# A change to a kernel

A Trainium2 kernel in raw Bass. Each change is traced through the code before it is run; then its result is given, and at the end why.

## The inputs

From the reference program:

~~~python
D_MODEL = 1024
BATCH = 1
SEQ = 512
DEPTH = 1
EPS = 1e-6
NEG = -1e30
A_HEADS = 8
A_KV_HEADS = 2
A_HEAD_DIM = 64
WINDOW = 128
BLOCK = 128
N_BUCKETS = 32
MAX_DISTANCE = 128
B_HEADS = 8
Q_LORA = 384
KV_LORA = 256
NOPE_DIM = 64
ROPE_DIM = 32
V_DIM = 64
ROPE_THETA = 10000.0
A_WIDTH = A_HEADS * A_HEAD_DIM
B_WIDTH = B_HEADS * V_DIM
MIX_WIDTH = A_WIDTH + B_WIDTH
IN_SPLITS = (A_WIDTH, A_KV_HEADS * A_HEAD_DIM, A_KV_HEADS * A_HEAD_DIM, Q_LORA, KV_LORA, ROPE_DIM)
IN_WIDTH = sum(IN_SPLITS)
N_EXPERTS = 16
EXPERT_FF = 1024
CAPACITY_FACTOR = 2
GRID_W = 64
CTX_LEN = 256
N_MIXERS = 2
A_HEADS_2 = 4
A_DK = 128
A_DV = 256
N_DIR = 2
CHUNK = 64
D_FF = 2816
A_PROJ = 2 * A_HEADS_2 * A_DK + A_HEADS_2 * A_DV + D_MODEL + 2 * N_DIR * A_HEADS_2
N_A = sum(1 for i in range(DEPTH) if i % N_MIXERS == 0)
N_B = DEPTH - N_A
_drawn_inputs = setup_inputs
def setup_inputs(seed=0):
    out = dict(first_inputs(seed))
    for name, value in second_inputs(seed + 1).items():
        if name != "x":
            out[name + "_2"] = value
    return out
def setup_inputs(seed=0):
    import zlib
    import numpy as np
    out = dict(_drawn_inputs(seed))
    spreads = {}
    factors = {'a_sink': 8.0,
     'b_mod_2': 3.183,
     'g_mix_2': 3.853,
     'g_ffn_2': 5.35,
     'a_head_gain_2': 8.0,
     'f_b_conv_2': 8.0}
    for name, (base, spread) in spreads.items():
        noise = np.random.default_rng([zlib.crc32(name.encode()), seed]).standard_normal(out[name].shape)
        drawn = base * np.exp(spread * noise) if base else spread * noise
        out[name] = __import__('jax').numpy.asarray(drawn.astype(out[name].dtype))
    for name, factor in factors.items():
        out[name] = (out[name] * factor).astype(out[name].dtype)
    return out
~~~

## The kernel

This version passes the check below. Parts that the changes do not touch are left out, as marked.

~~~python
from contextlib import ExitStack
import math
import numpy as np
import concourse.bass as bass
from concourse import mybir
F32 = mybir.dt.float32
F32R = mybir.dt.float32r
ALU = mybir.AluOpType
ACT = mybir.ActivationFunctionType
AX = mybir.AxisListType
P = 128
S = 512
D = 1024
NT = S // P
KD = D // P
HALF = 512
AH, AKV, AD = 8, 2, 64
CQ, CKV, ROPE, NOPE, VD = 384, 256, 32, 64, 64
BH, BW = 8, 96
# ... lines 20 to 22 left out
NEXP, CAP, PAIRS = 16, 64, 8
# ... lines 24 to 27 left out
CTXN = 256
NCT = CTXN // P
# ... lines 30 to 33 left out
SLOT = 2048
RINGN = 14
NCHUNK = 24 * PAIRS
RING = 0
# ... lines 38 to 40 left out
T16 = 33280
Z = 37376
QKV = 43136
SPARE = 51328
WORDS = 53190
SHARED = {
    "pe_front": "pe_ln1 pe_vec pe_bvec pe_vec2 pe_xT pe_z pe_T",
# ... lines 48 to 54 stand in the diff
    "pe_mlstm": "pe_cb pe_Ms pe_Mt pe_Mo pe_yT pe_w2",
    "pe_ffn": "pe_hF pe_up pe_dn",
    "act_stats": "ssq1 rs1s sqBq sqBk st2s sqA sqG rO2 ssq2 rs2s ssq3 rs3s rsAs rsMs ssq4 rs4s ssq5 rs5s",
# ... lines 58 to 60 left out
    "act_router": "h2T_a h2hi lge affT",
# ... lines 62 to 68 left out
    "dve_window": "As negA esA0 Aden Arec Ap ptA_d sumA",
    "dve_latent": "qb_d kv_d kr0 krr_t krr qkn qrr_t qk mc gcols sumG gate_row ql_b kl_b negB Brec Bp",
# ... lines 71 to 78 stand in the diff
SEM_OF = {step: name for name, steps in SHARED.items() for step in steps.split()}
class Marks:
# ... lines 81 to 88 left out
    def inc(self, name, key=0, by=1):
        shared = SEM_OF.get(name, name)
        self.count[shared] = self.count.get(shared, 0) + by
        self.here[name, key] = self.count[shared]
        return self.sem(name), by
    def at(self, name, key=0):
        return self.sem(name), self.value(name, key)
# ... lines 96 to 100 left out
def constants():
    ident = np.eye(P, dtype=np.float32)
# ... lines 103 to 117 left out
    return np.ascontiguousarray(np.concatenate([ident, slot, slotc, *rot], axis=1)), \
        np.ascontiguousarray(np.concatenate([hot, outside], axis=1))
C_LN1, C_CQ, C_CKV, C_OA, C_OB, C_GMIX, C_GFFN, C_BMOD, C_C, C_CC = 0, 8, 11, 13, 17, 21, 29, 37, 85, 93
# ... lines 121 to 126 stand in the diff
        M = Marks(nc, ctx, known)
        inc, at = M.inc, M.at
        base = -(-nc.sbuf_base // 32) * 32
        SB = ctx.enter_context(nc.sbuf_tensor("sb", [P, WORDS], F32))
        def place(name, off, n, dtype):
            return nc.alloc_sbuf_tensor_at(name, [P, n], dtype, offset=base + 4 * off)
        R_LOW = place("r_low", 0, 12288, F32R)
        R_MID = place("r_mid", 12288, 12288, F32R)
# ... lines 135 to 139 left out
        PS = ctx.enter_context(nc.psum_tensor("ps", [P, 8 * HALF], F32))
        def sb(off, *shape):
            n = int(np.prod(shape))
            v = SB[:, off:off + n]
            if len(shape) == 2:
                return v.rearrange("p (a b) -> p a b", a=shape[0])
            if len(shape) == 3:
                return v.rearrange("p (a b c) -> p a b c", a=shape[0], b=shape[1])
            return v
        def view(v, *shape):
            return v.rearrange("p (a b) -> p a b", a=shape[0])
        def bank(b, n=HALF):
            return PS[:, b * HALF:b * HALF + n]
# ... lines 153 to 157 left out
        ident, slot_row, slot_col, cosT, sinT = small(P), small(CAP), small(1), small(4, 16), small(4, 16)
# ... lines 159 to 168 left out
        ssq, rs = small(16), small(16)
# ... lines 170 to 173 left out
        mc = small(2, 48)
        gs1, gs2, gsc = small(8), small(8), small(8)
# ... lines 176 to 179 left out
        wg = view(place("gate_weights", where[0], KD * 16, F32)[:, :], KD)
        where[0] += KD * 16
        sm4 = small(8)
        aff = small(NT, 16)
# ... lines 184 to 209 left out
        bias = sb(QKV + 4096, AH, 384)
# ... lines 211 to 233 left out
        SLOT_AT = [RING + SLOT * n for n in range(12)] + [T16, T16 + SLOT]
# ... lines 235 to 242 left out
        yehi = place("r_yehi", YEHI, D, F32R)
        yelo = place("r_yelo", YE, D, F32R)
# ... lines 245 to 247 left out
        GT = place("r_gt", SPARE, S, F32R)
        sil = sb(SPARE + 512, S)
        onehot = view(place("r_onehot", SPARE + 1024, NT * P, F32R)[:, :], NT)
# ... lines 251 to 257 stand in the diff
        cn_hi = place("r_cnh", QKV + 6912, ALLN, F32R)[0:36, :]
        cn_lo = place("r_cnl", QKV + 6144, ALLN, F32R)[0:36, :]
        ident_r = place("r_id", QKV + 7680, 40, F32R)[0:36, :]
        gates = sb(Z, 5, ALLN)
        osig = sb(Z, NT, D)
        xs = sb(T16, NT, D)
        ym = sb(T16, NT, D)
# ... lines 265 to 280 left out
        PROJ = [("k", 0), ("k", 1), ("q", 0), ("q", 1)] + [("v", j) for j in range(4)] + [("o", j) for j in range(4)]
# ... lines 282 to 287 left out
        def proj_end(n):
            kind, j = PROJ[n]
            return {"k": ("pe_kc", 2 * j + 1), "q": ("pe_ql", 2 * j + 1), "v": ("pe_v", (j, 5)), "o": ("pe_o", (j, 3))}[kind]
        hT_hi = [R_H[:, k * S:(k + 1) * S] for k in range(KD)]
        hT_lo, hT_x = ([place(f"r_h{n}{k}", T16 + k * S, S, dt)[:, :] for k in range(KD)] for n, dt in (("l", F32R), ("x", F32)))
        hcT_hi = [R_H[:, 4096 + k * CTXN:4096 + (k + 1) * CTXN] for k in range(KD)]
        hcT_lo, hcT_x = ([place(f"r_c{n}{k}", (12288 + 11264, T16 + 7936)[k // 4] + k % 4 * CTXN, CTXN, dt)[:, :] for k in range(KD)]
                         for n, dt in (("l", F32R), ("x", F32)))
        wg_hi, wg_lo = (view(R_MID[:, 4096 + i * D:4096 + (i + 1) * D], KD) for i in range(2))
        yT_hi = [R_MID[:, k * S:(k + 1) * S] for k in range(KD)]
        yT_lo = [R_MID[:, 4096 + k * S:4096 + (k + 1) * S] for k in range(KD)]
        wo2_raw = [RAW[:, i * 4096:(i + 1) * 4096] for i in range(2)]
# ... lines 300 to 302 left out
        PIECES = [("up", j) for j in range(6)] + [("down", j) for j in range(3)] \
# ... lines 304 to 311 left out
        def piece_end(q):
            kind, j = PIECES[q]
# ... lines 314 to 325 left out
        bank_of = {}
        EXPERT_ORDER = [("g", 0), ("u", 0), ("g", 1), ("u", 1), ("y", 0), ("y", 1)]
        @block.tensor
        def _(pe):
# ... lines 330 to 336 left out
            def nb(key, *freed_by, banks=8):
                b = turn[0] % banks
                turn[0] += 1
                bank_of[key] = claim(b, *freed_by)
                return b
# ... lines 342 to 349 left out
            for t in range(NT):
                pe.wait_ge(*at(f"x_in{t}"))
                half, odd = divmod(t, 2)
                for k in range(KD):
# ... lines 354 to 356 left out
                    tr = pe.transpose(bank(b)[:, (k % 2) * 256 + odd * P:(k % 2) * 256 + (odd + 1) * P],
# ... lines 358 to 387 left out
            for j in range(10):
                freed = ("qT_" + "da"[j % 2], j) if j < 4 else ("kz", 3) if j == 4 else ("cT", j - 5)
                b = nb(("T", j), freed)
                for t in range(NT):
# ... lines 392 to 396 left out
                    tr = pe.transpose(bank(b)[:, t * P:(t + 1) * P], src, ident)
# ... lines 398 to 428 left out
            for b in range(8):
# ... lines 430 to 436 left out
                for i in range(4):
                    x = nb(("At", b, i), ("ptA_" + "da"[i % 2], (b, i)), banks=5)
                    pe.wait_ge(*at("Ap", (b, i)))
                    for kk in range(nk):
                        tr = pe.transpose(bank(x)[:, kk * P:(kk + 1) * P], pA[:, 4 * (b % 2) + i, kk * P:(kk + 1) * P], ident)
# ... lines 442 to 471 left out
            def turn_mod():
                for r in range(3):
                    x = nb(("mc", r), ("mc", r))
                    pe.wait_ge(*at("modrow", r))
                    for q in range(4):
                        tr = pe.transpose(bank(x)[:, q * P:(q + 1) * P], modrow[:, r, q * P:(q + 1) * P], ident)
                    tr.then_inc(*inc("pe_mc", r))
            def b_heads(h, banks=8):
                for j, src in enumerate((qb, kb)):
                    x = nb(("bT", h, j), (("ql_b", "kl_b")[j], h), banks=banks)
                    for t in range(NT):
                        tr = pe.transpose(PS[0:BW, x * HALF + t * P:x * HALF + (t + 1) * P], src[:, t, h * BW:(h + 1) * BW], ident)
# ... lines 484 to 516 left out
            for u in range(32):
# ... lines 518 to 521 left out
                for kk in range(NT):
                    tr = pe.transpose(bank(x)[:, kk * P:(kk + 1) * P], pB[u % 4][:, kk * P:(kk + 1) * P], ident)
# ... lines 524 to 533 left out
            def out_product(t, part):
                for hf in range(2):
                    x = nb(("wo", t, part, hf), ("x1", (t, part, hf)), banks=7)
                    for k in range(4 * part, 4 * part + 4):
# ... lines 538 to 543 stand in the diff
                    pe.wait_ge(*at("h2", (t, kh)))
                    for k in range(4):
                        tr = pe.transpose(bank(x)[:, k * P:(k + 1) * P], h2[:, t, (4 * kh + k) * P:(4 * kh + k + 1) * P], ident)
                    tr.then_inc(*inc("pe_h2T", (t, kh)))
            def logits(t):
                pe.wait_ge(*at("h2T_d", t))
                pe.wait_ge(*at("h2T_a", t))
                for k in range(KD):
                    mm = pe.matmul(PS[:, 7 * HALF + 16 * t:7 * HALF + 16 * (t + 1)], h2T[:, t % 2, k, :], wr[:, k, :],
                                   start=(k == 0), stop=(k == KD - 1))
                mm.then_inc(*inc("pe_lg", t))
# ... lines 555 to 560 stand in the diff
                    pe.wait_ge(*at("oTb", 7))
# ... lines 562 to 565 left out
                out_product(t, 1)
                if t:
# ... lines 568 to 578 stand in the diff
                tr = pe.transpose(bank(x)[:, t * 16:(t + 1) * 16], posr.bitcast(F32)[:, t * P:(t + 1) * P], ident[0:16, 0:16])
            tr.then_inc(*inc("pe_posT"))
# ... lines 581 to 596 left out
            def turn_xe(i):
                pe.wait_ge(*at("x_xe_d", i))
                pe.wait_ge(*at("x_xe_a", i))
                for j in range(2):
                    claim(6 + j, ("x_xT_" + "da"[j], i))
                    for q in range(4):
                        c, odd = divmod(4 * j + q, 2)
                        tr = pe.transpose(bank(6 + j)[:, q * P:(q + 1) * P], xe[:, 256 * c + odd:256 * (c + 1):2], ident)
                    tr.then_inc(*inc("x_pe_xT", (i, j)))
            def turn_act(i, e):
                claim(3, ("x_aT", (i, e)))
                pe.wait_ge(*at("x_act", (i, e)))
                for fb in range(4):
                    c, odd = divmod(fb, 2)
                    tr = pe.transpose(bank(3)[:, fb * P:(fb + 1) * P], act[:, 256 * c + odd:256 * (c + 1):2], ident)
# ... lines 612 to 676 left out
            for t in range(NT):
                pe.wait_ge(*at("xs", t))
                if t == NT - 1:
                    pe.wait_ge(*at("xn_a"))
                for k in range(KD):
                    x = nb(("hT", k), ("hT", k)) if t == 0 else bank_of["hT", k]
                    tr = pe.transpose(bank(x)[:, t * P:(t + 1) * P], xn[:, t, k * P:(k + 1) * P], ident)
                    if t == NT - 1:
# ... lines 685 to 696 stand in the diff
                row = ident_r[:, 32 * d + h:32 * d + h + 1].broadcast_to([36, P])
                for part in (cn_hi, cn_lo):
                    pe.matmul(PS[:, 6 * HALF + 256:7 * HALF], row, part[:, 0:CTXN], start=(part is cn_hi), stop=(part is cn_lo))
                for part in (cn_hi, cn_lo):
                    mm = pe.matmul(bank(7), row, part[:, CTXN:ALLN], start=(part is cn_hi), stop=(part is cn_lo))
                mm.then_inc(*inc("pe_cb", (h, d)))
            for m_, (kind, j) in enumerate(PROJ):
                pe.wait_ge(*at("plo", m_))
                w_h, w_l = view(p_hi(m_), KD), view(p_lo(m_), KD)
                if kind in "kq":
                    for (hi, lo, n), name in ((lat, kind + "l"), (con, "kc"))[0:2 if kind == "k" else 1]:
                        if m_ == 0 and name == "kc":
                            gate_rows(*con, "gc", "hcT_h", ("hcT_l", "hcT_l"))
                        for h in (2 * j, 2 * j + 1):
                            c = slice(h % 2 * P, (h % 2 + 1) * P)
                            x = nb((name, h), (name, h))
                            for k in range(KD):
# ... lines 714 to 720 stand in the diff
                        c = slice(t * P, (t + 1) * P)
                        mm = split_product(bank(x, 256), hi[k][:, c], lo[k][:, c], w_h[:, k, :], w_l[:, k, :], k == 0, k == KD - 1)
                    mm.then_inc(*inc("pe_" + kind, (j, tt)))
                if (kind, j) == ("o", 2):
# ... lines 725 to 727 left out
                if (kind, j) == ("v", 3):
                    x = nb("mcol", ("mcol", 0), ("floor", 0))
                    pe.wait_ge(*at("Mn", "last"))
                    for n in range(NT):
                        for i in range(2):
                            tr = pe.transpose(bank(x)[:, (2 * n + i) * 36:(2 * n + i + 1) * 36], Mn[0:36, i, n * P:(n + 1) * P],
                                              ident[0:36, 0:36])
                    tr.then_inc(*inc("pe_mcol"))
            def m_scores(u):
# ... lines 737 to 741 left out
                pe.matmul(bank(b + 1), qTm[:, h, n * P:(n + 1) * P], kTm[:, h, CTXN:ALLN], start=True, stop=True).then_inc(*inc("pe_Ms", u))
            def m_values(u):
# ... lines 744 to 748 left out
                for j in range(6):
                    mm = pe.matmul(bank(x, MDV), ptM[:, u % 2, j * P:(j + 1) * P], vm[:, j, h * MDV:(h + 1) * MDV],
                                   start=(j == 0), stop=(j == 5))
                mm.then_inc(*inc("pe_Mo", u))
# ... lines 753 to 758 stand in the diff
            m_scores(1)
            for u in range(16):
# ... lines 761 to 769 left out
                for j in range(6):
                    tr = pe.transpose(bank(4 + j // 3)[:, (j % 3) * P:(j % 3 + 1) * P], dw[u % 3][:, 0, j * P:(j + 1) * P], ident)
# ... lines 772 to 778 left out
            for k in range(KD):
                pe.wait_ge(*at("yn", int(k >= 6)))
                x = nb(("yT", k), ("yT_l", k))
                for t in range(NT):
                    tr = pe.transpose(bank(x)[:, t * P:(t + 1) * P], ym[:, t, k * P:(k + 1) * P], ident)
# ... lines 784 to 812 left out
            for t in range(NT):
                pe.wait_ge(*at("xf", t))
                for k in range(KD):
                    x = nb(("hF", k), ("hF_d", k)) if t == 0 else bank_of["hF", k]
                    tr = pe.transpose(bank(x)[:, t * P:(t + 1) * P], xs[:, t, k * P:(k + 1) * P], ident)
# ... lines 818 to 872 left out
        def _(eng):
            act_ = nc.scalar.activation
            def copy(o, i_, scale=1.0, bias=0.0):
                return act_(o, i_, ACT.Identity, bias=bias, scale=scale)
# ... lines 877 to 953 left out
            for n in range(4):
                g, e = divmod(n, 2)
                copy(kz[64 * e:64 * e + 64, g, :], bank(bank_of["T", 4])[64 * g:64 * g + 64, :],
                     scale=col2[64 * g:64 * g + 64, C_AK:C_AK + 1]).then_inc(*inc("kz", n))
# ... lines 958 to 966 left out
            for b in range(8):
# ... lines 968 to 981 left out
                for e in range(2):
                    a = copy(oT[:, 2 * g + e, n * P:(n + 1) * P], bank(bank_of["Ao", b])[:, e * P:(e + 1) * P],
                             scale=col1[:, C_OA + 2 * g + e:C_OA + 2 * g + e + 1])
# ... lines 985 to 1015 left out
            def b_exp(u):
# ... lines 1017 to 1019 left out
                act_(pB[u % 4], bank(bank_of["Bs", u]), ACT.Exp, bias=negB[:, u:u + 1],
                     accum_out=sumB[:, u:u + 1]).then_inc(*inc("Be", u))
            def b_out(g):
# ... lines 1023 to 1027 left out
                copy(oT[:, 4 + g // 2, g % 2 * 256:(g % 2 + 1) * 256], bank(bank_of["Bo", g], 256),
                     scale=col1[:, C_OB + g // 2:C_OB + g // 2 + 1]).then_inc(*inc("oTb", g))
# ... lines 1030 to 1051 left out
            act_(rO, rO, ACT.Sqrt).then_inc(*inc("rO2"))
            def h2_evac(t):
                eng.wait_ge(*at("pe_h2T", (t, 1)))
                if t >= 2:
                    eng.wait_ge(*at("pe_lg", t - 2))
# ... lines 1057 to 1075 stand in the diff
            def x_cols(i):
                eng.wait_ge(*at("x_pe_xT", (i, 1)))
                copy(xeT[:, 4:8, :], bank(7).rearrange("p (k q) -> p k q", k=4)).then_inc(*inc("x_xT_a", i))
            def y_rows(i, e):
                eng.wait_ge(*at("x_used", 24 * i + 16 + 4 * e + 3))
                b = 1 + e
                copy(ye[64 * e:64 * e + 64, 0:HALF], PS[0:64, b * HALF:(b + 1) * HALF]).then_inc(*inc("x_ye_a", (i, e)))
            x_rows(0)
            x_cols(0)
            for i in range(PAIRS):
# ... lines 1086 to 1103 left out
                copy(yehi[:, :], ye, scale=gcol[:, i % 2:i % 2 + 1]).then_inc(*inc("x_yhi", i))
# ... lines 1105 to 1108 left out
                copy(p_hi(n), p_raw(n)).then_inc(*inc("phi", n))
            round_proj(0)
# ... lines 1111 to 1141 stand in the diff
                    eng.wait_ge(*at("pe_cb", (h, d)))
                    copy(cb[h % 2][:, d, :], PS[:, 6 * HALF + 256:8 * HALF]).then_inc(*inc("cb", (h, d)))
# ... lines 1144 to 1160 left out
            for n, (kind, j) in enumerate(PROJ):
                if n + 2 < len(PROJ):
                    round_proj(n + 2)
                if kind == "k":
                    for h in (2 * j, 2 * j + 1):
                        eng.wait_ge(*at("pe_kl", h))
                        copy(kTm[:, h, CTXN:ALLN], bank(bank_of["kl", h]), scale=MDK ** -0.5).then_inc(*inc("kl", h))
                    for h in (2 * j, 2 * j + 1):
                        eng.wait_ge(*at("pe_kc", h))
                        copy(kTm[:, h, 0:CTXN], bank(bank_of["kc", h], CTXN), scale=MDK ** -0.5).then_inc(*inc("kc", h))
                if n == 0:
                    eng.wait_ge(*at("gabs"))
                    act_(gates[0:36, 2, :], gates[0:36, 2, :], ACT.Exp, scale=-1.0).then_inc(*inc("gexp"))
# ... lines 1174 to 1180 stand in the diff
                    eng.wait_ge(*at("pe_mcol"))
                    cols = bank(bank_of["mcol"], 288).rearrange("p (n j r) -> p n j r", j=2, r=36)
                    for d in range(2):
                        a = act_(floor[:, :, d, :], cols[:, :, 1, 32 * d:32 * d + 4], ACT.Exp, scale=-1.0)
                    a.then_inc(*inc("floor"))
                    eng.wait_ge(*at("cn", "last"))
                    copy(ident_r[:, 0:36], ident[0:36, 0:36])
                    copy(cn_hi, cn[0:36, :]).then_inc(*inc("cnh"))
                if kind == "o":
                    for t in range(NT):
                        eng.wait_ge(*at("pe_o", (j, t)))
# ... lines 1192 to 1261 left out
            for q, (kind, j) in enumerate(PIECES):
# ... lines 1263 to 1266 left out
                for f in (2 * j, 2 * j + 1) if kind == "up" else ():
# ... lines 1268 to 1272 left out
                    copy(conv[:, f % 3, :], bank(bank_of["gate", f]), scale=col2[:, C_CONV + NF + f:C_CONV + NF + f + 1],
                         bias=col2[:, C_BCONV + f:C_BCONV + f + 1]).then_inc(*inc("cv1", f))
# ... lines 1275 to 1285 left out
        def _(eng):
            ve = nc.vector
            def mean_eps(o, i_, n):
                return ve.tensor_scalar(o, i_, 1.0 / n, EPS, ALU.mult, ALU.add)
# ... lines 1290 to 1498 left out
            for t in range(NT):
                c = slice(4 + t, 5 + t)
                for part in range(2):
                    for hf in range(2):
                        o = x_res[:, t, hf * HALF:(hf + 1) * HALF]
                        if part:
                            eng.wait_ge(*at("x1", (t, 0, hf)))
                        eng.wait_ge(*at("pe_wo", (t, part, hf)))
                        ve.scalar_tensor_tensor(o, bank(bank_of["wo", t, part, hf]), rO[:, 4 * part + t:4 * part + t + 1], o,
                                                ALU.mult, ALU.add).then_inc(*inc("x1", (t, part, hf)))
                        if part and hf == 0:
                            eng.wait_ge(*at("ssq2", (t, 0)))
                            mean_eps(rs[:, c], ssq[:, 4 + 2 * t:5 + 2 * t], D).then_inc(*inc("rs2h", t))
# ... lines 1512 to 1517 stand in the diff
                eng.wait_ge(*at("rs2s", t))
                ve.reciprocal(rs[:, c], rs[:, c]).then_inc(*inc("rs2", t))
                eng.wait_ge(*at("rs2", t))
                for hf in range(2):
                    s_ = slice(hf * HALF, (hf + 1) * HALF)
                    ve.scalar_tensor_tensor(h2[:, t, s_], x_res[:, t, s_], rs[:, c], g2row[:, s_], ALU.mult, ALU.mult).then_inc(*inc("h2", (t, hf)))
# ... lines 1524 to 1534 left out
            ve.tensor_tensor(aff, tmp64, sm4[:, 4:8].unsqueeze(2).broadcast_to([P, NT, 16]), ALU.mult).then_inc(*inc("aff"))
# ... lines 1536 to 1621 left out
            def xn_rows(t):
                eng.wait_ge(*at("rs3s", t))
                ve.reciprocal(rs[:, 8 + t:9 + t], rs[:, 8 + t:9 + t]).then_inc(*inc("rs3", t))
                eng.wait_ge(*at("rs3", t))
                n = HALF if t == NT - 1 else D
                ve.tensor_scalar(xn[:, t, 0:n], x_res[:, t, 0:n], rs[:, 8 + t:9 + t], None, ALU.mult).then_inc(*inc("xs", t))
            def rest_of_proj(n):
                eng.wait_ge(*at("phi", n))
                ve.tensor_tensor(p_lo(n), p_raw(n), p_hi(n).bitcast(F32), ALU.subtract).then_inc(*inc("plo", n))
            rest_of_proj(0)
            rest_of_wg()
            for n in range(8):
# ... lines 1634 to 1641 stand in the diff
                    rs3_mean(n // 2 - 1)
            xn_rows(2)
            rs3_mean(3)
            xn_rows(3)
            for k in range(KD):
                eng.wait_ge(*at("pe_hT", k))
                ve.tensor_scalar(hT_x[k], bank(bank_of["hT", k]), gs1[:, k:k + 1], mc[:, 0, k:k + 1], ALU.mult, ALU.add).then_inc(*inc("hT", k))
                if k >= 2 and k % 2 == 0:
                    eng.wait_ge(*at("hT_h", k - 1))
# ... lines 1651 to 1658 stand in the diff
                x = bank_of[name] * HALF
                for q in range(4):
                    d = q % 2
                    src = PS[32 * q:32 * q + 4, x:x + n]
                    dst = gates[32 * d:32 * d + 4, q // 2, lo:lo + n]
                    a = ve.tensor_scalar(dst, src[:, ::-1] if d else src, col2[32 * q:32 * q + 4, C_BG:C_BG + 1], None, ALU.add)
# ... lines 1665 to 1673 stand in the diff
            eng.wait_ge(*at("gl"))
            ve.scalar_tensor_tensor(TM, LF, -1.0, LF, ALU.mult, ALU.max).then_inc(*inc("gabs"))
            eng.wait_ge(*at("gln"))
            ve.scalar_tensor_tensor(LF, LF, 0.0, TM, ALU.min, ALU.subtract).then_inc(*inc("lf"))
            eng.wait_ge(*at("lf"))
            one_row = ones[0:36, 0:1].broadcast_to([36, ALLN])
            ve.tensor_tensor_scan(BC, one_row, LF, 0.0, ALU.mult, ALU.add).then_inc(*inc("bc"))
            eng.wait_ge(*at("bc"))
            ve.tensor_tensor(CC, IT, BC, ALU.subtract).then_inc(*inc("cc"))
            eng.wait_ge(*at("cc"))
            ve.tensor_tensor_scan(TM, CC, CC, 0.0, ALU.max, ALU.max).then_inc(*inc("mm"))
            ve.tensor_copy(cn[0:36, :], CC)
            eng.wait_ge(*at("mm"))
            ve.tensor_tensor(BC, BC, TM, ALU.add).then_inc(*inc("bm"))
# ... lines 1688 to 1691 left out
            ve.tensor_copy(Mn[32:36, 1, :], gates[32:36, 3, CTXN:ALLN][:, ::-1]).then_inc(*inc("Mn", "last"))
            ve.tensor_copy(cn[32:36, 0:CTXN], gates[32:36, 4, 0:CTXN][:, ::-1])
            ve.tensor_copy(cn[32:36, CTXN:ALLN], gates[32:36, 4, CTXN:ALLN][:, ::-1]).then_inc(*inc("cn", "last"))
            for n, (kind, j) in enumerate(PROJ):
                if n + 2 < len(PROJ):
                    rest_of_proj(n + 2)
                if kind == "q":
                    for h in (2 * j, 2 * j + 1):
# ... lines 1700 to 1706 stand in the diff
                    eng.wait_ge(*at("bmod_in"))
                    for r, j4, i in GATE_AT:
                        row = modrow[32 * j4:32 * j4 + 1, r, :]
                        a = ve.tensor_tensor(row, row, bmrow[32 * j4:32 * j4 + 1, r - 1, :], ALU.add)
                    a.then_inc(*inc("gate_row"))
                if (kind, j) == ("v", 3):
                    eng.wait_ge(*at("floor"))
                    cols = bank(bank_of["mcol"], 288).rearrange("p (n j r) -> p n j r", j=2, r=36)
                    for d in range(2):
                        a = ve.tensor_scalar(negM[:, :, d, :], cols[:, :, 0, 32 * d:32 * d + 4], -1.0, None, ALU.mult)
                    a.then_inc(*inc("mcol"))
# ... lines 1718 to 1859 left out
        def _(eng):
# ... lines 1861 to 1863 left out
            def rows(dst, r, name, n):
                eng.dma_start(dst[r:r + n, :], I[name].rearrange("a (r c) -> (a r) c", c=P)).then_inc(*inc("vec_in", "last", 16))
            eng.dma_start(v2[C_CONV:C_CONV + 66, :], I["f_w_conv_2"].rearrange("a k (r c) -> (a k r) c", c=P)).then_inc(*inc("vec_in", "last", 16))
            rows(v2, C_BCONV, "f_b_conv_2", NF)
            rows(v2, C_HG, "a_head_gain_2", 8)
            for r, name in ((C_AQ, "a_q_norm_g"), (C_AK, "a_k_norm_g")):
                for e in range(2):
                    eng.dma_start(v2[r:r + 1, 64 * e:64 * e + 64], I[name]).then_inc(*inc("vec_in", "last", 16))
            eng.dma_start(v2[C_BQN:C_BQN + 1, 0:64], I["b_qn_g"]).then_inc(*inc("vec_in", "last", 16))
            eng.dma_start(v2[C_BKN:C_BKN + 1, 0:64], I["b_kn_g"]).then_inc(*inc("vec_in", "last", 16))
            for q in range(4):
                eng.dma_start(v2[C_BG:C_BG + 1, 32 * q:32 * q + 4], I["a_b_gate_2"][:, 4 * q:4 * q + 4]).then_inc(*inc("vec_in", "last", 16))
# ... lines 1876 to 1881 stand in the diff
            eng.memset(Mn[0:36, :, :], 0.0).then_inc(*inc("g0"))
# ... lines 1883 to 1885 left out
            for k in range(KD):
                eng.wait_ge(*at("hcT_h", k))
                eng.tensor_tensor(hcT_lo[k], hcT_x[k], hcT_hi[k].bitcast(F32), ALU.subtract).then_inc(*inc("hcT_l", k))
# ... lines 1889 to 1908 left out
        def _(sp):
# ... lines 1910 to 1934 left out
            def expert_load(c):
                kind, e = EXPERT_ORDER[c % 24 // 4]
                s = c % RINGN
                if c >= RINGN:
                    sp.wait_ge(*at("x_used", c - RINGN))
                sp.dma_start(ring[s].rearrange("p j f -> p (j f)"), experts["guy".index(kind)][c // 24 * 2 + e, c % 4]).then_inc(*inc(f"w_slot{s}", c, 16))
            sp.wait_ge(*at("pe_mod", 15))
            for c in range(4):
                expert_load(c)
            sp.wait_ge(*at("pe_Bo", 7))
# ... lines 1945 to 1960 stand in the diff
            for q in range(3, len(PIECES)):
# ... lines 1962 to 1973 left out
                    sp.dma_start(view(w_raw(n - 8), 4)[:, 0:nf, :], dwn[:, f0:f0 + nf, :]).then_inc(*inc(f"big{n % 3}", n, 16))
# ... lines 1975 to 1980 stand in the diff
                    for r, j4, i in GATE_AT:
                        sp.dma_start(bmrow[32 * j4:32 * j4 + 1, r - 1, :], I["b_mod_2"][:, (4 * r + j4) * HALF:(4 * r + j4 + 1) * HALF]).then_inc(*inc("bmod_in", 0, 16))
# ... lines 1983 to 2023 left out
~~~

## The check

Each version is built for the chip and then run in the instruction-level simulator with its race detector on. The run must end, and the outputs must be finite and agree with the reference within bounds. A version can fail by a data race, a semaphore race, a deadlock, NaN or inf, wrong values, a read of memory that it has not written, or a refusal by the build. The simulator fills memory that was never written with NaN and refuses most reads of bytes that still belong to an earlier tile. The race detector takes semaphore waits and drains, with what follows from them, as order. Queue order serves between TensorE's matmuls and transposes, except in the row-tile case below; on another engine it does not order a compute instruction's write after an earlier compute instruction's read, whatever the distance. It also counts as data races, when nothing orders them, two engines on one PSUM bank and 32-partition quadrant, reads included; two matmuls from different row tiles of one tiling mode into one bank and quadrant; and two Pool instructions in which different Q7 cores both read or both write the same 16 partitions, the cores being counted from each operand's start partition. A wait on an engine's compute instruction covers its earlier compute instructions. Most reads of SBUF or PSUM bytes last written under another tensor's name are refused, padding included.

## Change 1, to the kernel above

~~~diff
--- before.py
+++ after.py
@@ -48,7 +48,7 @@
     "pe_window": "pe_As pe_At pe_Ao pe_mod",
     "pe_latent": "pe_qb pe_kv pe_mc pe_bT pe_Bs pe_Bt pe_Bo pe_on",
     "pe_route": "pe_wo pe_h2T pe_lg pe_affT pe_posT",
-    "pe_proj": "pe_hT pe_hcT pe_gl pe_gc pe_kl pe_kc pe_ql pe_v pe_mcol pe_o",
+    "pe_proj": "pe_hT pe_gl pe_gc pe_kl pe_kc pe_ql pe_v pe_mcol pe_o",
     "pe_moe": "x_pe_posb x_pe_g x_pe_xe x_pe_xT x_pe_aT x_pe_sc x_used",
     "act_moe": "x_sil x_aT x_xe_a x_xT_a x_ye_a x_yhi",
     "dve_moe": "x_selcur x_onehot x_GT x_xe_d x_xT_d x_gcol x_act x_ye_d x_ylo x_add",
@@ -71,8 +71,9 @@
     "dve_router": "x1 rs2h h2 h2T_d h2lo lgx lgm lgs lgr aff topk sel slots pos posT",
     "pool_proj": "wg0 g0 hT_l hcT_l",
     "dve_ctx": "rsce rsc",
-    "act_ctx": "ssqc rscs xc",
-    "dve_proj": "xs hT hT_m hcT plo wg_lo gl gc gabs lf bc cc mm bm Mn cn ql v_d mcol",
+    "act_ctx": "ssqc rscs xc hcT vc",
+    "pe_ctx": "pe_hcT pe_vc",
+    "dve_proj": "xs hT hT_m plo wg_lo gl gc gabs lf bc cc mm bm Mn cn ql v_d mcol",
     "dve_mlstm": "cnl Mw Mw1 Mw3 Mw2 Mr Mp_d ptM_d yn yT_l w2lo x2m x2",
     "dve_ffn": "xf hF_d hm cv0 cv gm x3m x3 fin wlo",
 }
@@ -121,6 +122,8 @@
 C_CONV, C_BCONV, C_HG, C_AQ, C_AK, C_BQN, C_BKN, C_BG = 0, 66, 88, 96, 97, 98, 99, 100
 def program(nc, I, out, known):
     gate_dram = nc.dram_tensor("gate_rows_dram", (2, D), F32, kind="Internal").ap()
+    hc_dram = nc.dram_tensor("ctx_cols_dram", (P, KD * CTXN), F32, kind="Internal").ap()
+    vc_dram = nc.dram_tensor("ctx_values_dram", (P, NCT * HALF), F32, kind="Internal").ap()
     bvec_dram = nc.dram_tensor("bias_rows_dram", (AH, P, S), F32, kind="Internal").ap()
     ctx = ExitStack()
     with ctx:
@@ -251,7 +254,10 @@
         vm = sb(12288, 6, D)
         kTm = sb(18432, MH, ALLN)
         qTm = sb(21504, MH, S)
-        xc = [sb(SLOT_AT[10], D), sb(SLOT_AT[10] + D, D)]
+        xc = [sb(SLOT_AT[6], D), sb(SLOT_AT[6] + D, D)]
+        hcT = sb(SLOT_AT[7], KD, CTXN)
+        vc = sb(SLOT_AT[6], NCT, HALF)
+        w_vc = sb(SLOT_AT[10], KD, HALF)
         xn = sb(12288, NT, D)
         cn = sb(QKV + 6144, ALLN)
         Mn = sb(QKV + 6912, 2, S)
@@ -538,6 +544,36 @@
                         mm = pe.matmul(bank(x), oT[:, k, t * P:(t + 1) * P], w_o[:, k, hf * HALF:(hf + 1) * HALF],
                                        start=(k == 4 * part), stop=(k == 4 * part + 3))
                     mm.then_inc(*inc("pe_wo", (t, part, hf)))
+            def turn_context():
+                for tt in range(NCT):
+                    pe.wait_ge(*at("xc", tt))
+                for k in range(KD):
+                    if k % 2 == 0:
+                        x = nb(("hcT", k // 2), ("hcT", k + 1), banks=7)
+                    for tt in range(NCT):
+                        o = k % 2 * CTXN + tt * P
+                        tr = pe.transpose(bank(x)[:, o:o + P], xc[tt][:, k * P:(k + 1) * P], ident)
+                    if k % 2:
+                        tr.then_inc(*inc("pe_hcT", k // 2))
+            def turn_affinities():
+                x2 = nb("affT", ("affT", 0), banks=7)
+                pe.wait_ge(*at("aff"))
+                for t in range(NT):
+                    tr = pe.transpose(PS[0:16, x2 * HALF + t * P:x2 * HALF + (t + 1) * P], aff[:, t, :], ident)
+                tr.then_inc(*inc("pe_affT"))
+            def context_values():
+                pe.wait_ge(*at("w_vc"))
+                pe.wait_ge(*at("hcT", KD - 1))
+                for k in range(KD):
+                    for tt in range(NCT):
+                        if k == 0:
+                            nb(("vc", tt), ("vc", tt), banks=7)
+                        mm = pe.matmul(bank(bank_of["vc", tt]), hcT[:, k, tt * P:(tt + 1) * P], w_vc[:, k, :],
+                                       start=(k == 0), stop=(k == KD - 1))
+                        if k == KD - 1:
+                            mm.then_inc(*inc("pe_vc", tt))
+                    if k == 0:
+                        turn_affinities()
             def turn_h2(t):
                 for kh in range(2):
                     x = nb(("h2T", t, kh), ("h2T_" + "da"[kh], t), banks=7)
@@ -555,6 +591,8 @@
             pe.wait_ge(*at("wr_in"))
             pe.wait_ge(*at("w_o"))
             for t in range(NT):
+                if t == NT - 1:
+                    turn_context()
                 out_product(t, 0)
                 if t == 0:
                     out_squares(1)
@@ -568,11 +606,7 @@
                     logits(t - 1)
             turn_h2(3)
             logits(3)
-            x2 = nb("affT", ("affT", 0), banks=7)
-            pe.wait_ge(*at("aff"))
-            for t in range(NT):
-                tr = pe.transpose(PS[0:16, x2 * HALF + t * P:x2 * HALF + (t + 1) * P], aff[:, t, :], ident)
-            tr.then_inc(*inc("pe_affT"))
+            context_values()
             x = nb("posT", ("posT", 0), banks=7)
             pe.wait_ge(*at("pos"))
             for t in range(NT):
@@ -685,12 +719,6 @@
                         tr.then_inc(*inc("pe_hT", k))
             pe.wait_ge(*at("wg_lo"))
             gate_rows(*lat, "gl", "hT_h", ("hT_l", "hT_m"))
-            for k in range(KD):
-                x = nb(("hcT", k), ("hcT", k))
-                for t in range(NCT):
-                    pe.wait_ge(*at("xc", t))
-                    tr = pe.transpose(bank(x)[:, t * P:(t + 1) * P], xc[t][:, k * P:(k + 1) * P], ident)
-                tr.then_inc(*inc("pe_hcT", k))
             def m_bcast(h, d):
                 claim(6, ("cb", (h, d)))
                 claim(7, ("cb", (h, d)))
@@ -714,7 +742,7 @@
                                 mm = split_product(bank(x, n), w_h[:, k, c], w_l[:, k, c], hi[k], lo[k], k == 0, k == KD - 1)
                             mm.then_inc(*inc("pe_" + name, h))
                     continue
-                for tt in range(6 if kind == "v" else NT):
+                for tt in range(NCT if (kind, j) in (("v", 0), ("v", 1)) else 0, 6 if kind == "v" else NT):
                     x = nb((kind, j, tt), ("v_" + "da"[tt % 2], (j, tt)) if kind == "v" else ("osig", (j, tt)))
                     (hi, lo, n), t = (lat, tt) if kind == "o" else (con, tt) if tt < 2 else (lat, tt - 2)
                     for k in range(KD):
@@ -753,6 +781,7 @@
             pe.wait_ge(*at("ql", 3))
             pe.wait_ge(*at("kl", 3))
             pe.wait_ge(*at("kc", 3))
+            pe.wait_ge(*at("vc_in"))
             pe.wait_ge(*at("v_d", (3, 4)))
             pe.wait_ge(*at("v_a", (3, 5)))
             m_scores(0)
@@ -1057,19 +1086,41 @@
                 copy(h2T[:, t % 2, 4:8, :], bank(bank_of["h2T", t, 1]).rearrange("p (k q) -> p k q", k=4)).then_inc(*inc("h2T_a", t))
                 copy(h2hi[t][:, :], h2[:, t, :]).then_inc(*inc("h2hi", t))
             for t in range(NT):
+                if t == NT - 1:
+                    for k in range(KD):
+                        eng.wait_ge(*at("pe_hcT", k // 2))
+                        o = k % 2 * CTXN
+                        act_(hcT[:, k, :], bank(bank_of["hcT", k // 2])[:, o:o + CTXN], ACT.Identity, scale=gsc[:, k:k + 1],
+                             bias=mc[:, 1, k:k + 1]).then_inc(*inc("hcT", k))
                 if t:
                     h2_evac(t - 1)
+                if t == 1:
+                    eng.wait_ge(*at("rsce"))
+                    act_(rs[:, 12:14], rs[:, 12:14], ACT.Sqrt).then_inc(*inc("rscs"))
                 for hf in range(2):
                     eng.wait_ge(*at("x1", (t, 1, hf)))
                     act_(junk2[:, hf * HALF:(hf + 1) * HALF], x_res[:, t, hf * HALF:(hf + 1) * HALF], ACT.Square,
                          accum_out=ssq[:, 4 + 2 * t + hf:5 + 2 * t + hf]).then_inc(*inc("ssq2", (t, hf)))
                 eng.wait_ge(*at("rs2e", t))
                 act_(rs[:, 4 + t:5 + t], rs[:, 4 + t:5 + t], ACT.Sqrt).then_inc(*inc("rs2s", t))
+                if t == 0:
+                    eng.wait_ge(*at("xc_in"))
+                    for tt in range(NCT):
+                        if tt:
+                            eng.wait_ge(*at("ssqc", tt - 1))
+                        act_(sb(SLOT_AT[7], D), xc[tt], ACT.Square, accum_out=ssq[:, 12 + tt:13 + tt]).then_inc(*inc("ssqc", tt))
+                if t == 1:
+                    eng.wait_ge(*at("rsc"))
+                    for tt in range(NCT):
+                        copy(xc[tt], xc[tt], scale=rs[:, 12 + tt:13 + tt]).then_inc(*inc("xc", tt))
             h2_evac(3)
             eng.wait_ge(*at("lgm"))
             act_(tmp64, tmp64, ACT.Exp).then_inc(*inc("lge"))
             eng.wait_ge(*at("pe_affT"))
             copy(work, PS[0:16, bank_of["affT"] * HALF:(bank_of["affT"] + 1) * HALF]).then_inc(*inc("affT"))
+            for tt in range(NCT):
+                eng.wait_ge(*at("pe_vc", tt))
+                copy(vc[:, tt, :], bank(bank_of["vc", tt])).then_inc(*inc("vc", tt))
             def x_rows(i):
                 eng.wait_ge(*at("x_pe_xe", (i, 1)))
                 copy(xe[:, HALF:D], bank(7)).then_inc(*inc("x_xe_a", i))
@@ -1111,31 +1162,21 @@
             eng.wait_ge(*at("wg_in"))
             eng.wait_ge(*at("wg0"))
             copy(wg_hi.rearrange("p k (q c) -> p k q c", c=32)[:, :, :, 0:4], wg.rearrange("p k (q c) -> p k q c", c=4)).then_inc(*inc("wg_hi"))
-            eng.wait_ge(*at("xc_in"))
-            for t in range(NCT):
-                if t:
-                    eng.wait_ge(*at("ssqc", t - 1))
-                act_(sb(T16, D), xc[t], ACT.Square, accum_out=ssq[:, 12 + t:13 + t]).then_inc(*inc("ssqc", t))
             for t in range(NT):
                 eng.wait_ge(*at("x_add", (PAIRS - 1, 2 * t + 1)))
-                eng.wait_ge(*(at("ssq3", t - 1) if t else at("ssqc", NCT - 1)))
+                if t:
+                    eng.wait_ge(*at("ssq3", t - 1))
                 act_(sb(T16, D), x_res[:, t, :], ACT.Square, accum_out=ssq[:, 8 + t:9 + t]).then_inc(*inc("ssq3", t))
                 eng.wait_ge(*at("rs3e", t))
                 act_(rs[:, 8 + t:9 + t], rs[:, 8 + t:9 + t], ACT.Sqrt).then_inc(*inc("rs3s", t))
-                if t == 0:
-                    eng.wait_ge(*at("rsce"))
-                    act_(rs[:, 12:14], rs[:, 12:14], ACT.Sqrt).then_inc(*inc("rscs"))
             eng.wait_ge(*at("rs3", NT - 1))
             copy(xn[:, NT - 1, HALF:D], x_res[:, NT - 1, HALF:D], scale=rs[:, 11:12]).then_inc(*inc("xn_a"))
             for k in range(KD):
                 eng.wait_ge(*at("hT", k))
                 copy(hT_hi[k], hT_x[k]).then_inc(*inc("hT_h", k))
-            eng.wait_ge(*at("rsc"))
-            for t in range(NCT):
-                copy(xc[t], xc[t], scale=rs[:, 12 + t:13 + t]).then_inc(*inc("xc", t))
             round_proj(1)
+            eng.wait_ge(*at("hc_in"))
             for k in range(KD):
-                eng.wait_ge(*at("hcT", k))
                 copy(hcT_hi[k], hcT_x[k]).then_inc(*inc("hcT_h", k))
             def m_cb(h):
                 for d in range(2):
@@ -1174,7 +1215,7 @@
                     eng.wait_ge(*at("gexp"))
                     act_(gates[0:36, 2, :], gates[0:36, 2, :], ACT.Ln, bias=1.0).then_inc(*inc("gln"))
                 if kind == "v":
-                    for tt in (1, 3, 5):
+                    for tt in (1, 3, 5)[j < 2:]:
                         eng.wait_ge(*at("pe_v", (j, tt)))
                         copy(vm[:, tt, j * 256:(j + 1) * 256], bank(bank_of["v", j, tt], 256)).then_inc(*inc("v_a", (j, tt)))
                 if (kind, j) == ("v", 3):
@@ -1512,6 +1553,12 @@
                     if t and not part:
                         h2_evac(t - 1)
                         h2_rest(t - 1)
+                    if t == 1 and not part:
+                        eng.wait_ge(*at("ssqc", NCT - 1))
+                        mean_eps(rs[:, 12:14], ssq[:, 12:14], D).then_inc(*inc("rsce"))
+                    if t == 1 and part:
+                        eng.wait_ge(*at("rscs"))
+                        ve.reciprocal(rs[:, 12:14], rs[:, 12:14]).then_inc(*inc("rsc"))
                 eng.wait_ge(*at("rs2h", t))
                 eng.wait_ge(*at("ssq2", (t, 1)))
                 ve.scalar_tensor_tensor(rs[:, c], ssq[:, 5 + 2 * t:6 + 2 * t], 1.0 / D, rs[:, c], ALU.mult, ALU.add).then_inc(*inc("rs2e", t))
@@ -1634,8 +1681,6 @@
                 add_rows(PAIRS - 1, n)
                 if n == 3:
                     rs3_mean(0)
-                    eng.wait_ge(*at("ssqc", NCT - 1))
-                    mean_eps(rs[:, 12:14], ssq[:, 12:14], D).then_inc(*inc("rsce"))
                 if n in (4, 6):
                     xn_rows(n // 2 - 2)
                 if n in (5, 7):
@@ -1651,8 +1696,6 @@
                     ve.tensor_tensor(hT_lo[k - 1], hT_x[k - 1], hT_hi[k - 1].bitcast(F32), ALU.subtract).then_inc(*inc("hT_m", k - 1))
             eng.wait_ge(*at("hT_h", KD - 1))
             ve.tensor_tensor(hT_lo[KD - 1], hT_x[KD - 1], hT_hi[KD - 1].bitcast(F32), ALU.subtract).then_inc(*inc("hT_m", KD - 1))
-            eng.wait_ge(*at("rscs"))
-            ve.reciprocal(rs[:, 12:14], rs[:, 12:14]).then_inc(*inc("rsc"))
             IT, LF, TM, BC, CC = (gates[0:36, j, :] for j in range(5))
             def add_gate_bias(name, lo, n):
                 eng.wait_ge(*at("pe_" + name))
@@ -1665,9 +1708,6 @@
                 a.then_inc(*inc(name))
             eng.wait_ge(*at("g0"))
             add_gate_bias("gl", CTXN, S)
-            for k in range(KD):
-                eng.wait_ge(*at("pe_hcT", k))
-                ve.tensor_scalar(hcT_x[k], bank(bank_of["hcT", k], CTXN), gsc[:, k:k + 1], mc[:, 1, k:k + 1], ALU.mult, ALU.add).then_inc(*inc("hcT", k))
             rest_of_proj(1)
             add_gate_bias("gc", 0, CTXN)
             eng.wait_ge(*at("gc"))
@@ -1700,7 +1740,7 @@
                         eng.wait_ge(*at("pe_ql", h))
                         ve.tensor_copy(qTm[:, h, :], bank(bank_of["ql", h])).then_inc(*inc("ql", h))
                 if kind == "v":
-                    for tt in (0, 2, 4):
+                    for tt in (0, 2, 4)[j < 2:]:
                         eng.wait_ge(*at("pe_v", (j, tt)))
                         ve.tensor_copy(vm[:, tt, j * 256:(j + 1) * 256], bank(bank_of["v", j, tt], 256)).then_inc(*inc("v_d", (j, tt)))
                 if (kind, j) == ("v", 0):
@@ -1876,6 +1916,10 @@
             eng.dma_start(gq.rearrange("p a b -> p (a b)"), I["b_qr_g"].broadcast_to([P, ROPE])).then_inc(*inc("rope_in", 0, 16))
             eng.dma_start(gk.rearrange("p a b -> p (a b)"), I["b_kr_g"].broadcast_to([P, ROPE])).then_inc(*inc("rope_in", 0, 16))
             eng.dma_start(sink, I["a_sink"].broadcast_to([P, AH])).then_inc(*inc("rope_in", 0, 16))
+            eng.wait_ge(*at("hcT", KD - 1))
+            eng.dma_start(hc_dram, hcT.rearrange("p k q -> p (k q)")).then_inc(*inc("hc_out", 0, 16))
+            eng.wait_ge(*at("vc", NCT - 1))
+            eng.dma_start(vc_dram, vc.rearrange("p t f -> p (t f)")).then_inc(*inc("vc_out", 0, 16))
             eng.wait_ge(*at("x_used", NCHUNK - 1))
             eng.memset(R_MID[:, 4096:4096 + 2 * D].bitcast(F32), 0.0).then_inc(*inc("wg0"))
             eng.memset(gates[0:36, 0:2, :], 0.0)
@@ -1945,16 +1989,28 @@
             sp.dma_start(x_res, xv).then_inc(*inc("x_again", 0, 16))
             sp.dma_start(g2row, I["ln2_g"].broadcast_to([P, D])).then_inc(*inc("g2_in", 0, 16))
             sp.wait_ge(*at("pe_on", 1))
-            for c in range(4, 8):
-                expert_load(c)
-            sp.wait_ge(*at("pe_wo", (3, 1, 1)))
-            sp.dma_start(wg, I["a_w_in_2"].rearrange("a (k p) n -> p (a k) n", p=P)[:, :, 3072:3088]).then_inc(*inc("wg_in", 0, 16))
-            for c in range(8, NCHUNK):
-                expert_load(c)
-            sp.wait_ge(*at("x_used", NCHUNK - RINGN))
             for t in range(NCT):
                 sp.dma_start(xc[t], I["ctx_2"][0, t * P:(t + 1) * P, :]).then_inc(*inc("xc_in", 0, 16))
+            for c in range(4, 6):
+                expert_load(c)
             aw = I["a_w_in_2"].rearrange("a (k p) n -> p (a k) n", p=P)
+            sp.wait_ge(*at("pe_wo", (3, 1, 1)))
+            sp.dma_start(w_vc, aw[:, :, 1024:1024 + HALF]).then_inc(*inc("w_vc", 0, 16))
+            sp.dma_start(wg, I["a_w_in_2"].rearrange("a (k p) n -> p (a k) n", p=P)[:, :, 3072:3088]).then_inc(*inc("wg_in", 0, 16))
+            for c in (8, 9, 12, 13):
+                expert_load(c)
+            sp.wait_ge(*at("hc_out"))
+            sp.wait_ge(*at("pe_vc", NCT - 1))
+            expert_load(7)
+            expert_load(10)
+            expert_load(11)
+            sp.wait_ge(*at("vc_out"))
+            expert_load(6)
+            for c in range(RINGN, NCHUNK):
+                expert_load(c)
+            sp.wait_ge(*at("x_used", NCHUNK - 8))
+            for i in range(2):
+                sp.dma_start(sb((12288 + 11264, T16 + 7936)[i], 4 * CTXN), hc_dram[:, 4 * CTXN * i:4 * CTXN * (i + 1)]).then_inc(*inc("hc_in", 0, 16))
             ow = I["a_w_out_2"].rearrange("a (k p) n -> p (a k) n", p=P)
             uw = I["f_w_up_2"].rearrange("a (k p) n -> p (a k) n", p=P)
             freed = {8: proj_end(11), 9: ("pe_w2", (0, 3)), 10: ("pe_w2", (1, 3))}
@@ -1975,6 +2031,9 @@
             dwn = I["f_w_down_2"].rearrange("a (f p) n -> p (a f) n", p=P)
             for n, (kind, j) in enumerate(PROJ):
                 sp.wait_ge(*(at(*proj_end(n - 3)) if n >= 3 else at("x_used", NCHUNK - 10 + n)))
+                if n == 3:
+                    for t in range(NCT):
+                        sp.dma_start(vm[:, t, 0:HALF], vc_dram[:, t * HALF:(t + 1) * HALF]).then_inc(*inc("vc_in", 0, 16))
                 lo = {"k": 512, "q": 0, "v": 1024, "o": 2048}[kind] + 256 * j
                 sp.dma_start(view(p_raw(n), KD), aw[:, :, lo:lo + 256]).then_inc(*inc(f"proj{n % 3}", n, 16))
                 if n == 5:
~~~

### Trace

1. Hunks in order.
- SHARED: `pe_hcT` moves to a new `pe_ctx` with `pe_vc`; `hcT` moves from `dve_proj` to `act_ctx`, with `vc`.
- New DRAM tensors `hc_dram`, `vc_dram`.
- `xc` moves to slot 6; new `hcT` (slot 7), `vc` (slot 6), `w_vc` (slots 10 and 11).
- PE: new `turn_context`, `turn_affinities`, `context_values`, rotating over banks 0 to 6.
- PE: `turn_context` at t = 3; `context_values` replaces the affT block; the late hcT transposes go.
- PE, ACT, DVE: v projections j = 0, 1 skip tt 0, 1; PE waits `vc_in`.
- ACT: context norm and the hcT and vc evacuations move into the router phase; a wait on `hc_in` is added.
- DVE: `rsce`, `rsc` move; the `hcT_x` writes go.
- Pool: stores to `hc_dram`, `vc_dram`.
- SP: loads reordered; `w_vc`, `hc_in`, `vc_in` loads added.

2. Addresses in words. Slot 6 is 12288 to 14336, slot 7 is 14336 to 16384, `w_vc` holds 8 × 512 = 4096 words at 20480 to 24576. The old code loaded chunks 4 to 7 after `pe_on` 1, so slots 6 and 7 are free there; chunks 10 and 11 loaded after `pe_wo` (3,1,1), the same wait that now precedes `w_vc`. No allocation grows.

3. Context norm chain. `xc_in` counts two DMAs; both `inc` calls use key 0, so the wait is for 32. ACT squares into slot 7 at t = 0, the second square waiting `ssqc` 0. DVE at t = 1, part 0 waits `ssqc` 1, writes `rs[:, 12:14]`; ACT at t = 1 waits `rsce`, takes the root; DVE part 1 waits `rscs`; ACT waits `rsc`, then scales `xc` in place. Is the in-place write ordered after the squares' read? `rsc` follows `rsce`, which follows `ssqc` 1: yes. Is there a cycle? DVE reaches `rsce` after `h2_rest(0)`, which needs ACT's `h2_evac(0)`, placed before ACT's `rsce` wait. DVE's `rs2e` 1 comes after `rsc`, and ACT's squares at t = 1 need only `x1`. No cycle.

4. `turn_context`. k = 0, 2, 4, 6 claim four banks, freed by `hcT` 1, 3, 5, 7. Offsets: k even 0 and 128, k odd 256 and 384; 512 columns fill one bank. `pe_hcT` 0..3 fire at odd k; ACT waits `k // 2`. ACT's write to slot 7 follows the junk squares through `xc`, then `pe_hcT`. PE waits `xc` 1 before `out_product(3, 0)`; `xc` needs `rs2e` 1, hence `pe_wo` (1,1,·), issued earlier. Closed.

5. Could the four extra claims close a cycle? With seven banks, the hcT claims wait on the releases of the banks used seven claims earlier. At t = 2 the claims are wo(2,0)×2, h2T(1)×2 and wo(2,1)×2; the hcT claims therefore wait one claim of t = 1, then `x1` (2,0,0), (2,0,1) and `h2T_d` 1, all produced from PE work already issued. The next claims at t = 3 reach the hcT banks from the fourth onward: h2T(2,1) waits `hcT` 1, wo(3,1,0) and wo(3,1,1) wait `hcT` 3 and 5. ACT evacuates hcT at the head of t = 3, after `rs2e` 2, and before `h2_evac(2)`, which needs `pe_h2T` (2,1). From PE, `rs2e` 2 needs nothing later than `pe_wo` (2,1,·). The order is consistent. The body of `claim` and lines 562 to 570 are partly left out.

6. `context_values`. k = 0 claims two banks with `start=True`, then `turn_affinities` claims a third. Three consecutive claims of seven are distinct, so the transposes clear no written-bits of the open groups; the Trainium skill page "PSUM — Partial Sum Buffer" states that a first matmul clears only the bank holding its output. Each output is 512 columns, one bank. Both operands are fp32 in SBUF, as in `logits`. `aff` needs `lge` on ACT, which precedes ACT's `pe_affT` and `pe_vc` waits. `posT` is the fourth claim, a distinct bank. `w_vc` arrives after `pe_wo` (3,1,1) with no further SP wait. ACT reads the affT bank while PE writes vc banks: different banks.

7. `vc` overwrites `xc`. ACT's write waits `pe_vc`, which follows the transposes reading `xc` in PE order and covers them. The expert phase uses fixed `claim` calls on banks 3, 6, 7; whether other expert matmuls claim banks 0 to 5 is left out. The old affT and posT banks had the same need, and ACT's `vc` copies precede `x_rows(0)`.

8. Ring reloads. Slot 7 waits `hc_out` (Pool's read of `hcT`) and `pe_vc` 1 (PE's read); slots 10, 11 wait `pe_vc` 1; slot 6 waits `vc_out`. Chunks 0 to 13 each load once: 0–3, 4, 5, 8, 9, 12, 13, 7, 10, 11, 6. Each slot has its own semaphore. SP's waits need no expert consumption. Pool's new waits stand before its `x_used` wait; earlier Pool lines are loads only in the printed part.

9. The `hc_in` loads target `hcT_x`: 23552 to 24576 for k 0..3, and T16 + 7936 = 41216 to 42240 for k 4..7, matching `(12288 + 11264, T16 + 7936)[k // 4]`. The first is the upper half of slot 11. NCHUNK = 192; the last chunk on slot 11 is 179 (179 mod 14 = 11), on slot 13 it is 181. The wait is `x_used` 184, which covers both. The second range lies above `hT_x` (33280 to 37376) and slot 13 (35328 to 37376), inside Z + 3840, just past `gates` (5 × 768 = 3840 words, ending at 41216). Is it idle at chunk 184, while the last pair still runs? Z begins at 37376 and QKV at 43136; the expert buffers `xe`, `xeT`, `act`, `ye` and `h2hi` are placed in lines left out. Whether one overlaps 41216 to 42240 cannot be read. The deliberate choice of 184 differs from the former 178.

10. Names. The DMA writes through `sb(...)`, so under tensor `"sb"`. ACT reads `copy(hcT_hi[k], hcT_x[k])`, where `hcT_x[k]` is `place("r_cx{k}", ...)`, a separate tensor allocated at the same address. Before, DVE wrote those bytes as `hcT_x[k]`; that write is removed. Now nothing writes `r_cx0`..`r_cx7` under their own names, and the last writer of the bytes is `"sb"`. Does the passing code show such a crossing allowed? `hT_x` and `hcT_x` exist as separate F32 placements beside the F32R `hT_lo` and `hcT_lo` at the same address, written and read under one name each; `cn` is read as `sb` and `cn_lo` written as its own name. No printed line reads across names. The check refuses most reads of bytes last written under another tensor's name, so ACT's first copy after `hc_in`, k = 0, is likely refused, on every schedule.

11. Remaining places. `vc_in` writes `vm[:, 0:2, 0:512]` through `sb`, read as `vm`: same name. It is issued after `proj_end(0)`; `vm` overlaps `xn`, whose PE reads precede `pe_kc` 1. SP's earlier `vc_out` wait orders the DRAM read. The slices `[j < 2:]` give (3, 5) and (2, 4) for j < 2, matching PE's tt 2..5. Columns 1024 to 1536 match v, j = 0, 1. The removed `ssqc` wait on the T16 junk no longer guards anything. Each shared semaphore keeps one engine.

12. Weighing. The name mismatch of step 10 is certain from printed lines. A race at step 9 would come earlier but rests on unseen placements. The forecast is a refused read of `hcT_x[0]`.

Verdict before the run: it reads memory that it has not written, or goes out of bounds (chance of passing: 14 in 100).

### Result

The version read memory that it had not written, or went out of bounds.

~~~text
RuntimeError: Attempt to read data for sbuf tensor r_cx0_131 (id: 89) accessed memory that's potentially conflicting with
  - sb (line 133, 
~~~

## Why change 1 failed

Another version passed the same check. Against the failing version:

~~~diff
--- before.py
+++ after.py
@@ -297,8 +297,10 @@
         hT_hi = [R_H[:, k * S:(k + 1) * S] for k in range(KD)]
         hT_lo, hT_x = ([place(f"r_h{n}{k}", T16 + k * S, S, dt)[:, :] for k in range(KD)] for n, dt in (("l", F32R), ("x", F32)))
         hcT_hi = [R_H[:, 4096 + k * CTXN:4096 + (k + 1) * CTXN] for k in range(KD)]
-        hcT_lo, hcT_x = ([place(f"r_c{n}{k}", (12288 + 11264, T16 + 7936)[k // 4] + k % 4 * CTXN, CTXN, dt)[:, :] for k in range(KD)]
-                         for n, dt in (("l", F32R), ("x", F32)))
+        CTX_AT = 12288 + 11264, T16 + 7936
+        hcT_lo = [place(f"r_cl{k}", CTX_AT[k // 4] + k % 4 * CTXN, CTXN, F32R)[:, :] for k in range(KD)]
+        hc_half = [place(f"r_cx{i}", CTX_AT[i], 4 * CTXN, F32) for i in range(2)]
+        hcT_x = [hc_half[k // 4][:, k % 4 * CTXN:(k % 4 + 1) * CTXN] for k in range(KD)]
         wg_hi, wg_lo = (view(R_MID[:, 4096 + i * D:4096 + (i + 1) * D], KD) for i in range(2))
         yT_hi = [R_MID[:, k * S:(k + 1) * S] for k in range(KD)]
         yT_lo = [R_MID[:, 4096 + k * S:4096 + (k + 1) * S] for k in range(KD)]
@@ -2010,7 +2012,7 @@
                 expert_load(c)
             sp.wait_ge(*at("x_used", NCHUNK - 8))
             for i in range(2):
-                sp.dma_start(sb((12288 + 11264, T16 + 7936)[i], 4 * CTXN), hc_dram[:, 4 * CTXN * i:4 * CTXN * (i + 1)]).then_inc(*inc("hc_in", 0, 16))
+                sp.dma_start(hc_half[i][:, :], hc_dram[:, 4 * CTXN * i:4 * CTXN * (i + 1)]).then_inc(*inc("hc_in", 0, 16))
             ow = I["a_w_out_2"].rearrange("a (k p) n -> p (a k) n", p=P)
             uw = I["f_w_up_2"].rearrange("a (k p) n -> p (a k) n", p=P)
             freed = {8: proj_end(11), 9: ("pe_w2", (0, 3)), 10: ("pe_w2", (1, 3))}
~~~

The rule comes from the check's own statement: most reads of SBUF or PSUM bytes last written under another tensor's name are refused. The change removes the VectorE write `ve.tensor_scalar(hcT_x[k], ...)` and fills those bytes with `sp.dma_start(sb((12288 + 11264, T16 + 7936)[i], 4 * CTXN), hc_dram[...])`, which writes under `"sb"`. `hcT_x[k]` is still `place(f"r_c{n}{k}", ...)`, a separate tensor at the same address: `r_cx0` covers words 23552 to 23808 of the first load's 23552 to 24576. After `at("hc_in")` ScalarE runs `copy(hcT_hi[k], hcT_x[k])`, and k = 0 reads `r_cx0`, last written as `sb`. The message names both tensors. It does not name the instruction; this copy is the likely one, since the Pool reader waits on `hcT_h`. In the kernel before the change, the removed VectorE write gave each `r_cx` tensor a writer under its own name.

The repair places two tensors, `hc_half`, makes `hcT_x` slices of them and points the DMA at `hc_half[i][:, :]`. Writer and reader now share a name; the addresses and sizes of the slices and transfers, and the waits, are unchanged, so it mends the naming and moves no byte.

By the code only the checker objects: the addresses match, and the wait for 32 covers both DMAs, so a chip would read the loaded data (not run).

The trace in hindsight. Step 10 decided it, with the right writer, tensor and name rule.

Steps 5, 7, 8 and 9 rested partly on left-out lines (`claim`, the expert banks, earlier Pool lines, the expert buffers' placement). The passing version keeps the addresses 23552 and 41216 and the wait on `x_used` 184 in the listed hunks, and alters only names there. Its pass therefore settles step 9's doubt about an overlap at 41216 to 42240 for the simulator's race detector, along with the cycle and bank doubts of steps 5 and 7. It settles nothing about the chip.

To carry over. When a change replaces the writer of a buffer made with `place`, as here with a DMA in place of an engine write, check that the new destination is the same named tensor that the readers use; an `sb(...)` view at the same offset is a different tensor to the checker.
